# Transformer block: adaptive norm, sink attention, pooling mixer, gated MLP

A Trainium2 kernel in raw Bass, and a series of changes to it. Each change is traced through the code, then its result is given.

The kernel computes one block with hand-placed semaphores: each engine runs its own instruction stream, and `mm3` forms the projections and the MLP products from high and low parts in three matmuls. With two 512-token halves `NT` is 8, and the attention loop runs `it` from 0 to `NT + 1` as a pipeline: tile `it` is projected, tile `a = it - 1` is scored, and tile `z = it - 2` is attended and mixed. PSUM is one tensor `ps` of eight banks that the tensor engine fills and the scalar and vector engines empty; bank 2 takes Q, bank 3 the pooling branch, and bank 4 holds KV in columns 0 to 255 and two sums of squares in columns 256 and 257. `sum_squares(t)` makes those sums, raises `ssm_ps`, and `evac_ssm(t)` copies them out and raises `ssm_done`. `keep_busy` issues matmuls on `ones` into part of bank 2 and raises no semaphore.

## The inputs

The reference program's inputs, by name, type and shape:

~~~text
x: float32 [1, 1024, 1024]
c: float32 [1, 1024]
w_ada: float32 [1, 1024, 6144]
b_ada: float32 [1, 6144]
norm1_gain: float32 [1, 1024]
w_in: float32 [1, 1024, 1280]
q_gain: float32 [1, 64]
k_gain: float32 [1, 64]
attn_sinks: float32 [1, 8]
rel_bias_table: float32 [32, 8]
w_pool: float32 [1, 4, 128, 128]
pool_scale: float32 [1, 512]
attn_out_gain: float32 [1, 512]
pool_out_gain: float32 [1, 512]
w_out: float32 [1, 1024, 1024]
norm2_gain: float32 [1, 1024]
w_gate: float32 [1, 1024, 2816]
w_up: float32 [1, 1024, 2816]
w_down: float32 [1, 2816, 1024]
~~~

## The kernel

This version passes the check below. Parts that the changes do not touch are left out, as marked.

~~~python
import math
from contextlib import ExitStack
import numpy as np
import concourse.bass as bass
from concourse import mybir
ALU = mybir.AluOpType
ACT = mybir.ActivationFunctionType
AX = mybir.AxisListType
F32 = mybir.dt.float32
F32R = mybir.dt.float32r
P = 128
EPS = 1e-6
NEG = -1e30
CHUNK = 64
HD = 64
NQ = 8
NKV = 2
BUCKETS = 32
MAXDIST = 128
WINDOWS = (2, 4, 8, 16)
HALO = 16
def bucket_onehot():
# ... lines 23 to 32 left out
def first_tile_weights():
    t = np.arange(P)
    return np.stack([1.0 / np.minimum(t + 1, w) for w in WINDOWS]).astype(np.float32)
def build_program(nc, x, c, w_ada, b_ada, norm1_gain, w_in, q_gain, k_gain, attn_sinks, rel_bias_table,
                  w_pool, pool_scale, attn_out_gain, pool_out_gain, w_out, norm2_gain, w_gate, w_up,
                  w_down, identity, onehot, inv_count, out):
    SEQ, D = x.shape[1], x.shape[2]
    NT = SEQ // P
    KT = D // P
    QW = NQ * HD
    KVW = 2 * NKV * HD
    PW = D - QW
    IN = QW + KVW + PW
    NP = len(WINDOWS)
    NPR = NQ // 2
    F = w_gate.shape[2]
    NF = F // P
    NPAIR = NF // 2
    HALF = 512
    NH = D // HALF
    RING = 4
# ... lines 54 to 57 left out
    rel_dram = nc.dram_tensor("rel_scratch", (NQ, CHUNK, 3 * CHUNK), F32, kind="Internal").ap()
    mixed_dram = nc.dram_tensor("mixed_scratch", (NT, P, KT * P), F32, kind="Internal").ap()
    with ExitStack() as ctx:
        def sb(name, shape, dt=F32, at=None):
            return (at or ctx).enter_context(nc.sbuf_tensor(name, shape, dt))
        def sem(name):
            return ctx.enter_context(nc.semaphore(name))
# ... lines 65 to 84 left out
        def place(name, shape, offset, dt=F32):
            return nc.alloc_sbuf_tensor_at(name, shape, dt, offset=offset)
        def row_of(offset, *rows):
            made = []
            for name, shape in rows:
                made.append(place(name, shape, offset))
                offset += -(-math.prod(shape[1:]) * 4 // 32) * 32
            return made
        KB = 1024
        BASE = nc.sbuf_base
        RAW = BASE + 96 * KB
        XIN = RAW + 32 * KB
        MIX = XIN + 16 * KB
        GU = XIN + 32 * KB
# ... lines 99 to 150 left out
        ps = ctx.enter_context(nc.psum_tensor("ps", [P, 8, HALF], F32))
        def bank(b):
            return ps[:, b, :]
        def x_transposed(t, k):
            return ps[:, (6 if t == 1 else 0) + k // 4, k % 4 * P:(k % 4 + 1) * P]
        def bank4(b):
            return ps[:, b, :].rearrange("p (a b) -> p a b", a=4)
        C0, N1, N2, AO, PO, BA = 0, KT, 2 * KT, 3 * KT, 3 * KT + 4, 4 * KT
        QG = BA + 6 * KT
        KG = QG + 1
        NV = KG + 1
        SCALE1, SHIFT1, GATE1, SHIFT2, SCALE2, GATE2 = 1, 0, 2, 3, 4, 5
        BG = (GATE1, SCALE2, SHIFT2)
        ADA = (SCALE1, SHIFT1, *BG, GATE2)
        pieces = [(mm, k) for mm in BG for k in range(KT)]
        FOLDS = (3, 5, 5, 5, 5, 1, 0, 0)
        SCALED = ((), (), (), (), (), (0, 1, 2), (3, 4, 5), (6, 7))
        DVE_FIRST = ((0, 2, 4, 6, 7), tuple(range(KT)))
        SUMMED = {2: GATE1, 4: SCALE2, 6: SHIFT2}
# ... lines 170 to 216 left out
        q_chain, kv_chain, p_chain = sem("q_chain"), sem("kv_chain"), sem("p_chain")
        q_evac, kv_evac, p_evac = sem("q_evac"), sem("kv_evac"), sem("p_evac")
        sqqk_done = sem("sqqk_done")
        ssqk_done = sem("ssqk_done")
# ... lines 221 to 255 left out
        def out_banks(t, part):
            return 0 if part == 0 and t >= 2 else 2
        def piece_view(n):
            return stage[:, n % RING, :]
        def first_view(v, k):
            if v == 0:
                return ada_in_raw[:, k, :]
            return (ada_in_wi if k < KT // 2 else ada_in_ht)[:, k % (KT // 2), :]
        def piece_landed(eng, n):
            eng.wait_ge(stage_in[n % RING], 16 * (n // RING + 1))
# ... lines 266 to 286 left out
            def load_gu(f, first=False):
                if not first:
                    sp.wait_ge(gu_lo_done, 2 * f - 1)
                sp.dma_start(raw_g[:, :, :], wg_d[:, bass.ds(f * P, P)].rearrange("(k p) n -> p k n", p=P)
                             ).then_inc(rg_in, 16)
                if not first:
                    sp.wait_ge(gu_lo_done, 2 * f)
                sp.dma_start(raw_u[:, :, :], wu_d[:, bass.ds(f * P, P)].rearrange("(k p) n -> p k n", p=P)
                             ).then_inc(ru_in, 16)
            def load_down(p, first=False):
                if not first:
                    sp.wait_ge(wd_lo_done, 2 * p)
                sp.dma_start(raw_d[:, :, :], wd_d[bass.ds(p * 2 * P, 2 * P), :].rearrange("(q p) n -> p q n", p=P)
                             ).then_inc(rd_in, 16)
            def load_residual(b, t0, t1):
                sp.dma_start(x1[:, t0:t1, :], x_d[t0 * P:t1 * P, :].rearrange("(t p) d -> p t d", p=P)
                             ).then_inc(xres_in[b], 16)
            def load_mixed(t):
                sp.wait_ge(mixed_out, 16 * (t + 1))
                sp.dma_start(m_raw[:, :, t * P:(t + 1) * P], mixed_dram[t].rearrange("p (k t) -> p k t", k=KT)
                             ).then_inc(m_in_sem[t], 16)
# ... lines 308 to 338 left out
        def _(act):
# ... lines 340 to 355 left out
            def load_x(t):
                if t >= 2:
                    act.wait_ge(xn_done, t - 1)
                act.dma_start(x_st[:, t % 2, :], x_d[t * P:(t + 1) * P, :]).then_inc(x_in[t % 2], 16)
            def norm_x(t):
                act.wait_ge(x_in[t % 2], 16 * (t // 2 + 1))
                if t >= 2:
                    act.wait_ge(hlo_done, t - 1)
                xt = xn[:, t % 2, :]
                act.activation(xt, x_st[:, t % 2, :], ACT.Square, accum_out=ssx[:, t:t + 1]).then_inc(ssx_done, 1)
                act.wait_ge(rsx_done, t + 1)
                act.activation(xt, x_st[:, t % 2, :], ACT.Copy, scale=rsx[:, t:t + 1]).then_inc(xn_done, 1)
                if t + 2 < NT:
                    load_x(t + 2)
            def h_high(t):
                act.wait_ge(h_evac, t + 1)
                if t >= 2:
                    act.wait_ge(p_chain, t - 1)
                act.activation(ht_hi[:, t % 2].rearrange("p k t -> p (k t)"), xn[:, t % 2, :], ACT.Copy).then_inc(hhi_done, 1)
            def wi_high(j):
                act.wait_ge(wi_in[j], 16)
                act.activation(wi_hi[:, j, :], wi_raw[:, j, :], ACT.Copy).then_inc(wi_hi_done, 1)
            def h_rows_act(t, k0, k1):
                act.wait_ge(xT_done, t + 1)
                for k in range(k0, k1):
                    last = act.activation(xn[:, t % 2, k * P:(k + 1) * P], x_transposed(t, k), ACT.Identity,
                                          scale=a1[:, k:k + 1], bias=mod_col[:, 1, k:k + 1])
                last.then_inc(h_evac if k1 == KT else h0_first, 1)
# ... lines 384 to 417 left out
            def evac_pt(t, ch):
                act.wait_ge(pt_done, 2 * t + ch + 1)
                if t >= 1:
                    act.wait_ge(pv_done, 2 * (t - 1) + ch + 1)
                act.activation(pt_sb[:, ch], bank4(5 + ch), ACT.Copy).then_inc(pt_evac, 1)
            def evac_o(t, ch):
                act.wait_ge(pv_done, 2 * t + ch + 1)
                if t >= 1 and ch == 0:
                    act.wait_ge(mixed_out, 16 * t)
                    act.wait_ge(sqm_done, t)
                o = bank(ch).rearrange("p (r h q) -> p r h q", r=NPR, h=2)
                for h in range(2):
                    last = act.activation(mT[h * HD:(h + 1) * HD, 0:NPR, ch * CHUNK:(ch + 1) * CHUNK],
                                          o[h * HD:(h + 1) * HD, :, h, :], ACT.Copy)
                last.then_inc(o_evac, 1)
            def exps(a, ch):
                act.wait_ge(nmax_done, 2 * a + ch + 1)
                for r in range(NPR):
                    act.activation(s_sb[:, ch, r, :], s_sb[:, ch, r, :], ACT.Exp,
                                   bias=nmax[:, ch, r:r + 1], accum_out=rowsum[:, ch, r:r + 1])
                act.activation(sinkex[:, ch, :], sinkin[:, ch, :], ACT.Exp).then_inc(exp_done, 1)
            def evac_ssm(t):
                act.wait_ge(ssm_ps, t + 1)
                act.activation(ssm[:, t, :], bank(4)[:, KVW:KVW + 2], ACT.Copy).then_inc(ssm_done, 1)
            def split_m(t):
                act.wait_ge(m_in_sem[t], 16)
                tok = slice(t * P, (t + 1) * P)
                act.activation(h_hi[:, :, tok], m_raw[:, :, tok], ACT.Copy).then_inc(mhi_done, 1)
            def wo_high(k):
                act.wait_ge(wo_scaled, k + 1)
                act.activation(wo_hi[:, k, :], wo_raw[:, k, :], ACT.Copy).then_inc(wo_hi_done, 1)
            for it in range(NT + 2):
# ... lines 450 to 456 left out
                if it < NT:
                    act.wait_ge(q_chain, it + 1)
                    if it >= 1:
                        act.wait_ge(qkn_done, it)
                    act.activation(qkv[:, 0:QW], bank(2), ACT.Copy).then_inc(q_evac, 1)
                    if it >= 1:
                        act.wait_ge(ssqk_done, it)
                    act.wait_ge(q_evac, it + 1)
                    act.activation(sq_qk[:, 0:NQ, :].rearrange("p h d -> p (h d)"), qkv[:, 0:QW], ACT.Square)
                if 0 <= z:
# ... lines 467 to 546 left out
            def split_g(f, b):
                act.wait_ge(rg_in, 16 * f + 16)
                act.activation(wgu[b][0][:, :, :], raw_g[:, :, :], ACT.Copy).then_inc(gu_hi_done, 1)
            def split_u(f, b):
                act.wait_ge(ru_in, 16 * f + 16)
                act.activation(wgu[b][2][:, :, :], raw_u[:, :, :], ACT.Copy).then_inc(gu_hi_done, 1)
            def split_gu(f, b, first=False):
                if not first:
                    act.wait_ge(up_chain, 2 * (f - 1))
                split_g(f, b)
                split_u(f, b)
            def h2_high(t):
                act.wait_ge(h2_evac, t + 1)
                act.activation(h_hi[:, :, t * P:(t + 1) * P], xn2[t % 2][:, :].rearrange("p (k t) -> p k t", k=KT),
                               ACT.Copy).then_inc(h2hi_done, 1)
# ... lines 562 to 579 left out
            def split_down(p, first=False):
                if not first:
                    act.wait_ge(down_chain, 2 * NT * p)
                for q in range(2):
                    act.wait_ge(wd_scaled, 2 * p + q + 1)
                    act.activation(wd_hi[:, q, :], raw_d[:, q, :], ACT.Copy).then_inc(wd_hi_done, 1)
            def gated(f, par, q, n, first=False):
                act.wait_ge(gate_chain, 2 * f + n + 1)
                if not (first and n == 0):
                    act.wait_ge(actf_done, 2 * f + n)
                act.activation(silu_sb[:, :], bank(2 * n), ACT.Silu).then_inc(silu_done, 1)
                act.wait_ge(actf_done, 2 * f + n + 1)
                act.activation(act_hi[:, par, q, n * HALF:(n + 1) * HALF], act_f[:, :], ACT.Copy).then_inc(acthi_done, 1)
# ... lines 593 to 619 left out
        def _(pool):
            chain = [0]
            def link(ins):
                chain[0] += 1
                ins.then_inc(pool_chain, 1)
                pool.wait_ge(pool_chain, chain[0])
# ... lines 626 to 632 left out
            def rsqrt_mean(dst, mean, src, n, done):
                link(pool.tensor_scalar(mean, src, 1.0 / n, EPS, ALU.mult, ALU.add))
                pool.tensor_tensor(dst, mean, mhalf[:, 0:src.shape[-1]], ALU.pow).then_inc(done, 1)
            def rms_x(t):
                pool.wait_ge(ssx_done, t + 1)
                rsqrt_mean(rsx[:, t:t + 1], msx[:, t:t + 1], ssx[:, t:t + 1], D, rsx_done)
            def rms_mix(t):
                pool.wait_ge(ssm_done, t + 1)
                rsqrt_mean(rsm[:, t, :], msm[:, t, :], ssm[:, t, :], QW, rsm_done)
            def m_low(t):
                pool.wait_ge(mhi_done, t + 1)
                tok = slice(t * P, (t + 1) * P)
                pool.tensor_tensor(h_lo[:, :, tok], m_raw[:, :, tok], h_hi[:, :, tok].bitcast(F32),
                                   ALU.subtract).then_inc(mlo_done, 1)
# ... lines 647 to 650 left out
            for it in range(NT + 2):
                a, z = it - 1, it - 2
                if 0 <= a < NT:
# ... lines 654 to 658 left out
                    E = HALO + P
# ... lines 660 to 676 left out
            def low_part(f, b, s):
                pool.wait_ge(gu_hi_done, 2 * f + s + 1)
                pool.tensor_tensor(wgu[b][2 * s + 1][:, :, :], (raw_g, raw_u)[s][:, :, :],
                                   wgu[b][2 * s][:, :, :].bitcast(F32), ALU.subtract).then_inc(gu_lo_done, 1)
            def low_gu(f, b):
                low_part(f, b, 0)
                low_part(f, b, 1)
# ... lines 684 to 692 left out
            def scale_down(p):
                pool.wait_ge(rd_in, 16 * p + 16)
                for q in range(2):
                    pool.tensor_tensor(raw_d[:, q, :], raw_d[:, q, :], g2bc[:, :], ALU.mult).then_inc(wd_scaled, 1)
            def low_down(p):
                for q in range(2):
                    pool.wait_ge(wd_hi_done, 2 * p + q + 1)
                    pool.tensor_tensor(wd_lo[:, q, :], raw_d[:, q, :], wd_hi[:, q, :].bitcast(F32),
                                       ALU.subtract).then_inc(wd_lo_done, 1)
# ... lines 702 to 707 left out
            def pair_step(p, last=False):
                if not last:
                    low_gu(2 * p + 2, 0)
                scale_down(p)
                low_down(p)
                if not last:
                    low_gu(2 * p + 3, 1)
# ... lines 715 to 720 left out
            def link(ins):
                chain[0] += 1
                ins.then_inc(dve_chain, 1)
                dve.wait_ge(dve_chain, chain[0])
# ... lines 725 to 729 left out
            def small_vectors():
                dve.wait_ge(vcol_ps, 1)
                link(dve.tensor_copy(vcol[:, 0:NV], bank(7)[:, 0:NV]))
                dve.tensor_scalar(vcol[:, QG:QG + 1], vcol[:, QG:QG + 1], HD ** -0.5, None, ALU.mult).then_inc(vcol_done, 1)
                dve.tensor_copy(gmix[:, :], vcol[:, AO:AO + KT])
                dve.wait_ge(rel_ps, 1)
                dve.tensor_copy(rel_sb, bank(6)[0:NQ, 0:3 * CHUNK]).then_inc(rel_done, 1)
# ... lines 737 to 762 left out
            def fold_gate2(k):
                dve.wait_ge(g2_in[k % 3], 16 * (k // 3 + 1))
                if k == 0:
                    dve.tensor_scalar(g2_acc[:, :], g2_stage[:, 0, :], cact[:, 0, 0:1], None, ALU.mult).then_inc(g2_used, 1)
                    return
                dve.wait_ge(g2_used, k)
                dve.scalar_tensor_tensor(out=g2_acc[:, :], in0=g2_stage[:, k % 3, :], scalar=cact[:, 0, k:k + 1],
                                         in1=g2_acc[:, :], op0=ALU.mult, op1=ALU.add
                                         ).then_inc(g2_used if k < KT - 1 else g2_acc_done, 1)
            def take_gate2():
                dve.wait_ge(g2_red_done, 1)
                dve.wait_ge(gate_in, 32)
                for n in range(NH):
                    last = dve.tensor_tensor(g2bc[:, n * HALF:(n + 1) * HALF], g2bc[:, n * HALF:(n + 1) * HALF], bank(6 + n),
                                             ALU.add)
                last.then_inc(g2_done, 1)
# ... lines 779 to 792 left out
            def gain_columns(dst, idx, gain):
                link(dve.scalar_tensor_tensor(out=dst[:, :], in0=mod_col[:, idx, :], scalar=1.0,
                                              in1=vcol[:, gain:gain + KT], op0=ALU.add, op1=ALU.mult))
            def probs(a, ch):
                dve.wait_ge(exp_done, 2 * a + ch + 1)
                link(dve.tensor_tensor(den[:, ch, :], rowsum[:, ch, :], sinkex[:, ch, :], ALU.add))
                link(dve.reciprocal(rden[:, ch, :], den[:, ch, :]))
                dve.tensor_tensor(s_sb[:, ch], s_sb[:, ch], rden[:, ch, :].unsqueeze(2).broadcast_to([P, NPR, P]),
                                  ALU.mult).then_inc(prob_done, 1)
# ... lines 802 to 811 left out
            def scale_wo(it):
                for k in SCALED[it]:
                    dve.wait_ge(wo_in[k // 4], 16 * 4)
                    dve.scalar_tensor_tensor(out=wo_raw[:, k, :], in0=wo_raw[:, k, :], scalar=gmix[:, k:k + 1],
                                             in1=g1bc[:, :], op0=ALU.mult, op1=ALU.mult).then_inc(wo_scaled, 1)
            def wo_low(k):
                dve.wait_ge(wo_hi_done, k + 1)
                dve.tensor_tensor(wo_lo[:, k, :], wo_raw[:, k, :], wo_hi[:, k, :].bitcast(F32),
                                  ALU.subtract).then_inc(wo_lo_done, 1)
# ... lines 821 to 834 left out
            def h_rows(t):
                dve.wait_ge(xT_done, t + 1)
                for k in range(KT):
                    last = dve.tensor_scalar(xn[:, t % 2, k * P:(k + 1) * P], x_transposed(t, k), a1[:, k:k + 1],
                                             mod_col[:, 1, k:k + 1], ALU.mult, ALU.add)
                last.then_inc(h_evac, 1)
            def h_low(t):
                dve.wait_ge(hhi_done, t + 1)
                if t >= 2:
                    dve.wait_ge(p_chain, t - 1)
                dve.tensor_tensor(ht_lo[:, t % 2].rearrange("p k t -> p (k t)"), xn[:, t % 2, :],
                                  ht_hi[:, t % 2].rearrange("p k t -> p (k t)").bitcast(F32),
                                  ALU.subtract).then_inc(hlo_done, 1)
            def wi_low(j):
                dve.wait_ge(wi_hi_done, j + 1)
                dve.tensor_tensor(wi_lo[:, j, :], wi_raw[:, j, :], wi_hi[:, j, :].bitcast(F32),
                                  ALU.subtract).then_inc(wi_lo_done, 1)
            def h_low_first(half, high, done):
                dve.wait_ge(high, 1)
                ks = slice(half * KT // 2, (half + 1) * KT // 2)
                dve.tensor_tensor(ht_lo[:, 0, ks].rearrange("p k t -> p (k t)"), xn[:, 0, half * HALF:(half + 1) * HALF],
                                  ht_hi[:, 0, ks].rearrange("p k t -> p (k t)").bitcast(F32),
                                  ALU.subtract).then_inc(done, 1)
# ... lines 858 to 943 left out
                    for d in range(2):
                        last = dve.tensor_tensor(kn[:, :, d, :], kv,
                                                 rs_qk[:, NQ:].unsqueeze(2).broadcast_to([P, NKV, HD]), ALU.mult)
                    last.then_inc(qkn_done, 1)
                if 0 <= z:
                    dve.wait_ge(sqm_done, z + 1)
                    s = sq_m[:, :, :].rearrange("p (g k) t -> p g k t", g=2)
                    link(dve.tensor_tensor(s[:, :, 0:2, :], s[:, :, 0:2, :], s[:, :, 2:4, :], ALU.add))
                    if z >= 1:
                        dve.wait_ge(ssm_ps, z)
                    dve.tensor_tensor(sq_s[:, :, :], s[:, :, 0, :], s[:, :, 1, :], ALU.add).then_inc(sqs_done, 1)
                if it in SUMMED:
                    take(SUMMED[it], (0, 1))
                    if SUMMED[it] == SCALE2:
                        gain_columns(a2, 2, N2)
                if it < NT:
                    for n in range(sum(FOLDS[:it]), sum(FOLDS[:it + 1])):
                        fold(n)
                    if it < NT - 1:
                        scale_wo(it)
                if it == NT:
                    wo_low(6)
                    wo_low(7)
            def h2_rows(t):
                dve.wait_ge(x2T_done, t + 1)
                for k in range(KT):
                    last = dve.tensor_scalar(xn2[t % 2][:, k * P:(k + 1) * P], ps[:, 4 + k // 4, (k % 4) * P:(k % 4 + 1) * P],
                                             a2[:, k:k + 1], mod_col[:, 3, k:k + 1], ALU.mult, ALU.add)
                last.then_inc(h2_evac, 1)
                dve.wait_ge(h2hi_done, t + 1)
                tok = slice(t * P, (t + 1) * P)
                dve.tensor_tensor(h_lo[:, :, tok], xn2[t % 2][:, :].rearrange("p (k t) -> p k t", k=KT),
                                  h_hi[:, :, tok].bitcast(F32), ALU.subtract).then_inc(h2_done, 1)
            mixed_sum(0, 1)
            for t in range(1, NT):
                if t + 1 < NT:
                    mixed_sum(t + 1, 0)
                mixed_sum(t, 1)
                h2_rows(t - 1)
                if t <= KT // 2:
                    fold_gate2(2 * t - 2)
                    fold_gate2(2 * t - 1)
            h2_rows(NT - 1)
            take_gate2()
            def gated(f, par, q, n, first=False):
                dve.wait_ge(silu_done, 2 * f + n + 1)
                dve.wait_ge(up_chain, 2 * f + n + 1)
                if not first:
                    dve.wait_ge(actlo_done, 2 * f + n)
                dve.tensor_tensor(act_f[:, :], silu_sb[:, :], bank(2 * n + 1), ALU.mult).then_inc(actf_done, 1)
                dve.wait_ge(acthi_done, 2 * f + n + 1)
                tok = slice(n * HALF, (n + 1) * HALF)
                dve.tensor_tensor(act_lo[:, par, q, tok], act_f[:, :], act_hi[:, par, q, tok].bitcast(F32),
                                  ALU.subtract).then_inc(actlo_done, 1)
            def add_down(p):
                for j in range(NT * NH):
                    t, n = j // NH, j % NH
                    dve.wait_ge(down_chain, NT * NH * p + j + 1)
                    xt = x1[:, t, n * HALF:(n + 1) * HALF]
                    dve.tensor_tensor(xt, xt, bank(4 + j % 4), ALU.add).then_inc(down_evac, 1)
            def pair_step(p, par):
                for n in range(2):
                    gated(2 * p, par, 0, n)
                add_down(p - 1)
                for n in range(2):
                    gated(2 * p + 1, par, 1, n)
            gated(0, 0, 0, 0, first=True)
            gated(0, 0, 0, 1)
            gated(1, 0, 1, 0)
            gated(1, 0, 1, 1)
            with dve.Fori(0, (NPAIR - 1) // 2) as j:
                pair_step(2 * j + 1, 1)
                pair_step(2 * j + 2, 0)
            add_down(NPAIR - 1)
        @block.tensor
        def _(pe):
            def mm3(dst, s_hi, s_lo, m_hi, m_lo, start, stop):
                pe.matmul(dst, s_hi, m_hi, start=start, stop=False)
                pe.matmul(dst, s_hi, m_lo, start=False, stop=False)
                return pe.matmul(dst, s_lo, m_hi, start=False, stop=stop)
            def sum_partitions(order, banks):
                pe.wait_ge(ada_used, KT * (order - 1))
                for n, b in enumerate(banks):
                    last = pe.matmul(bank(b), ones[:, :], acc[:, order % 2, n * HALF:(n + 1) * HALF],
                                     start=True, stop=True)
                last.then_inc(red_done, 1)
            def sum_columns(order, b):
                pe.wait_ge(ada_used, KT * (order - 1))
                for k in range(KT):
                    last = pe.matmul(bank(b)[:, k:k + 1], acc[:, order % 2, k * P:(k + 1) * P], ones[:, 0:1],
                                     start=True, stop=True)
                last.then_inc(red_done, 1)
            pe.wait_ge(c_in, 32)
            pe.transpose(bank(3)[:, 0:KT], vrow[0:KT, :], ident[0:KT, 0:KT]).then_inc(c_ps, 1)
            def column_piece(v, b, k, start):
                pe.wait_ge(ada_in[v][k], 16)
                for m in range(KT):
                    pe.matmul(bank(b)[:, m:m + 1], first_view(v, k)[:, m * P:(m + 1) * P], cact[:, 0, k:k + 1],
                              start=start and m == 0, stop=False)
            def column_rest(v, b):
                pe.wait_ge(acc1_done, v + 1)
                for m in range(KT):
                    last = pe.matmul(bank(b)[:, m:m + 1], acc[:, v, m * P:(m + 1) * P], ones[:, 0:1],
                                     start=v == 1 and m == 0, stop=m == KT - 1)
                last.then_inc(red_done, 1)
            def sum_ada(order, banks):
                if ADA[order] == GATE1:
                    sum_partitions(order, banks)
                else:
                    sum_columns(order, banks[0])
            def transpose_x(t, z):
                pe.wait_ge(xn_done, t + 1)
                if t >= 2:
                    pe.wait_ge(h_evac, t)
                if z >= 0:
                    pe.wait_ge(o_evac, 2 * z + 2)
                for k in range(KT):
                    last = pe.transpose(x_transposed(t, k), xn[:, t % 2, k * P:(k + 1) * P], ident[:, :])
                last.then_inc(xT_done, 1)
            pe.wait_ge(cact_done, 1)
            column_piece(0, 4, 1, True)
            column_piece(0, 4, 3, False)
            column_piece(0, 4, 5, False)
            pe.wait_ge(vrow_in, 16 * 9)
            pe.transpose(bank(7)[:, 0:NV], vrow[0:NV, :], ident[0:NV, 0:NV]).then_inc(vcol_ps, 1)
            pe.wait_ge(table_in, 32)
            pe.matmul(bank(6)[0:NQ, 0:3 * CHUNK], table_sb, onehot_sb, start=True, stop=True).then_inc(rel_ps, 1)
            pe.wait_ge(set_pool, 1)
            column_rest(0, 4)
            transpose_x(0, -1)
            def keep_busy(n):
                for _ in range(n):
                    pe.matmul(bank(2)[:, 0:P], ones[:, :], ones[:, :], start=True, stop=True)
            keep_busy(16)
            column_rest(1, 5)
            pe.wait_ge(rel_done, 1)
            transpose_x(1, -1)
            keep_busy(10)
            pe.wait_ge(mod_done, 2)
            def project_first():
                pe.wait_ge(hlo0_first, 1)
                for k in range(KT):
                    if k == KT // 2:
                        pe.wait_ge(hlo_done, 1)
                    pe.wait_ge(wi_lo_done, k + 1)
                    for dst, cols, done in ((bank(2), slice(0, QW), q_chain),
                                            (bank(4)[:, 0:KVW], slice(QW, QW + KVW), kv_chain),
                                            (bank(3), slice(QW + KVW, IN), p_chain)):
                        last = mm3(dst, ht_hi[:, 0, k, :], ht_lo[:, 0, k, :], wi_hi[:, k, cols], wi_lo[:, k, cols],
                                   k == 0, k == KT - 1)
                        if k == KT - 1:
                            last.then_inc(done, 1)
            def project(t, dst, cols, done):
                b = t % 2
                for k in range(KT):
                    last = mm3(dst, ht_hi[:, b, k, :], ht_lo[:, b, k, :], wi_hi[:, k, cols], wi_lo[:, k, cols],
                               k == 0, k == KT - 1)
                last.then_inc(done, 1)
            def transpose_probs(t, ch):
                pe.wait_ge(prob_done, 2 * t + ch + 1)
                for r in range(NPR):
                    last = pe.transpose(bank4(5 + ch)[:, r, :], s_sb[:, ch, r, :], ident[:, :])
                last.then_inc(pt_done, 1)
            def attend(t, ch):
                pe.wait_ge(pt_evac, 2 * t + ch + 1)
                if ch == 0:
                    pe.wait_ge(v_done, t + 1)
                v = v_mix[:, t % 3] if ch == 0 else v_nat[:, t % 2]
                for g in range(NKV):
                    last = pe.matmul(bank(ch)[:, g * 2 * P:(g + 1) * 2 * P], v[:, g].rearrange("p a d -> p (a d)"),
                                     pt_sb[:, ch, 2 * g:2 * g + 2, :].rearrange("p r q -> p (r q)"),
                                     start=True, stop=True)
                last.then_inc(pv_done, 1)
            def pool_linear(t):
                pe.wait_ge(mixp_done, t + 1)
                pe.wait_ge(pT_evac, t + 1)
                pe.wait_ge(wpl_done, 1)
                for g in range(NP):
                    last = pe.matmul(bank4(7)[:, g, :], wpl[:, g, :], mix_p[:, g, :], start=True, stop=True)
                last.then_inc(y_done, 1)
            def sum_squares(t):
                pe.wait_ge(sqs_done, t + 1)
                pe.wait_ge(kv_evac, min(t + 3, NT))
                if t >= 1:
                    pe.wait_ge(ssm_done, t)
                for g in range(2):
                    last = pe.matmul(bank(4)[:, KVW + g:KVW + g + 1], sq_s[:, g, :], ones[:, 0:1], start=True, stop=True)
                last.then_inc(ssm_ps, 1)
            def out_chain(t, part):
                k0 = part * (KT // 2)
                for k in range(k0, k0 + KT // 2):
                    for n in range(NH):
                        tok = slice(t * P, (t + 1) * P)
                        col = slice(n * HALF, (n + 1) * HALF)
                        last = mm3(bank(out_banks(t, part) + n), h_hi[:, k, tok], h_lo[:, k, tok], wo_hi[:, k, col],
                                   wo_lo[:, k, col], k == k0, k == k0 + KT // 2 - 1)
                last.then_inc((oa_chain, op_chain)[part], 1)
            for it in range(NT + 2):
                a, z = it - 1, it - 2
                if it == NT + 1:
                    keep_busy(12)
                    pe.wait_ge(mlo_done, 1)
                    pe.wait_ge(wo_lo_done, KT // 2)
                    out_chain(0, 0)
                if it == 0:
                    project_first()
                elif it < NT:
                    pe.wait_ge(hlo_done, it + 1)
                    pe.wait_ge(q_evac, it)
                    project(it, bank(2), slice(0, QW), q_chain)
                if 0 <= z:
                    pool_linear(z)
                    transpose_probs(z, 0)
                    transpose_probs(z, 1)
                if it == NT:
                    pe.wait_ge(q_evac, NT)
                    keep_busy(6)
                if 0 <= a < NT:
                    pe.wait_ge(qkn_done, a + 1)
                    if a >= 1:
                        pe.wait_ge(pt_evac, 2 * a - 1)
                    for r in range(NPR):
                        last = pe.transpose(bank4(5)[:, r, :], qn[:, 2 * r:2 * r + 2, :].rearrange("p h d -> p (h d)"),
                                            ident[:, :])
                    last.then_inc(qT_done, 1)
                    pe.wait_ge(p_evac, a + 1)
                    if a >= 1:
                        pe.wait_ge(y_evac, a)
                    for g in range(NP):
                        last = pe.transpose(bank4(7)[:, g, :], p_sb[:, g * P:(g + 1) * P], ident[:, :])
                    last.then_inc(pT_done, 1)
                if it == NT + 1:
                    pe.wait_ge(mlo_done, 2)
                    pe.wait_ge(x1a_done, 1)
                    out_chain(1, 0)
                    sum_squares(z - 1)
                if 0 <= z and it != NT:
                    if it - 1 in SUMMED:
                        pe.wait_ge(mod_done, 2 + it // 2)
                    attend(z, 0)
                if 0 <= a < NT:
                    if a >= 1:
                        pe.wait_ge(pt_evac, 2 * a)
                    for g in range(NKV):
                        last = pe.transpose(bank(6)[:, g * P:(g + 1) * P], kn[:, g].rearrange("p a d -> p (a d)"),
                                            ident[:, :])
                    last.then_inc(kT_done, 1)
                if 0 <= z and it != NT:
                    attend(z, 1)
                if 1 <= z < NT - 2:
                    sum_squares(z - 1)
                if 1 <= it < NT:
                    pe.wait_ge(kv_evac, it)
                    project(it, bank(4)[:, 0:KVW], slice(QW, QW + KVW), kv_chain)
                if 1 <= it < NT - 1:
                    transpose_x(it + 1, z)
                if it == NT:
                    keep_busy(10)
                if 0 <= a < NT:
                    pe.wait_ge(qT_evac, a + 1)
                    pe.wait_ge(kT_evac, a + 1)
                    for ch in range(2):
                        for r in range(NPR):
                            own, other = a % 2, (3 - a % 2 if ch == 0 else 2 + a % 2)
                            kk = kT[:, r // 2, own:other + 1:other - own, :]
                            last = pe.matmul(bank4(5 + ch)[:, r, :], qbd[:, r, ch].rearrange("p h q -> p (h q)"),
                                             kk, start=True, stop=True)
                        last.then_inc(score_done, 1)
                if it == NT:
                    attend(z, 0)
                    attend(z, 1)
                    sum_squares(z - 1)
                if 1 <= it < NT:
                    pe.wait_ge(p_evac, it)
                    project(it, bank(3), slice(QW + KVW, IN), p_chain)
                if it in SUMMED:
                    pe.wait_ge(h_evac, min(it + 2, NT))
                    pe.wait_ge(o_evac, 2 * z + 2)
                    sum_ada(it // 2 + 1, (0, 1))
            pe.wait_ge(wo_lo_done, KT)
            pe.wait_ge(x1a_done, 2)
            out_chain(0, 1)
            sum_squares(NT - 1)
            def transpose_x2(t):
                pe.wait_ge(xn2_done, t + 1)
                if t >= 1:
                    pe.wait_ge(h2_evac, t)
                for k in range(KT):
                    last = pe.transpose(ps[:, 4 + k // 4, (k % 4) * P:(k % 4 + 1) * P], xn2[t % 2][:, k * P:(k + 1) * P],
                                        ident[:, :])
                last.then_inc(x2T_done, 1)
            pe.wait_ge(o_evac, 2 * NT)
            for t in range(1, NT):
                if t + 1 < NT:
                    pe.wait_ge(mlo_done, t + 2)
                    if t >= 2:
                        pe.wait_ge(x1a_done, t + 1)
                    out_chain(t + 1, 0)
                pe.wait_ge(x1_done, t)
                out_chain(t, 1)
                if t == 1:
                    pe.wait_ge(ssm_done, NT)
                transpose_x2(t - 1)
                if t == NT - 2:
                    pe.wait_ge(g2_acc_done, 1)
                    for n in range(NH):
                        last = pe.matmul(bank(6 + n), ones[:, :], g2_acc[:, n * HALF:(n + 1) * HALF], start=True, stop=True)
                    last.then_inc(g2_red_done, 1)
            def feature_block(f, b, first=False):
                for n in range(2):
                    tok = slice(n * HALF, (n + 1) * HALF)
                    for s, chain_done in ((0, gate_chain), (1, up_chain)):
                        if n == 0:
                            pe.wait_ge(gu_lo_done, 2 * f + s + 1)
                        if first:
                            pe.wait_ge(h2_done, NT // 2 if n == 0 else NT)
                            pe.wait_ge(x1a_done if n == 0 else x1_done, NT)
                        if not first:
                            pe.wait_ge((silu_done, actf_done)[s], 2 * (f - 1) + n + 1)
                        for k in range(KT):
                            last = mm3(bank(2 * n + s), wgu[b][2 * s][:, k, :], wgu[b][2 * s + 1][:, k, :],
                                       h_hi[:, k, tok], h_lo[:, k, tok], k == 0, k == KT - 1)
                        last.then_inc(chain_done, 1)
                        if first and n == 0 and s == 0:
                            transpose_x2(NT - 1)
            def down(p, par, first=False):
                pe.wait_ge(wd_lo_done, 2 * p + 2)
                for j in range(NT * NH):
                    t, n = j // NH, j % NH
                    if j in (0, NT * NH // 2):
                        pe.wait_ge(actlo_done, 4 * p + (3 if j == 0 else 4))
                    if first and j == 2:
                        pe.wait_ge(g2_done, 1)
                    if not first or j >= 4:
                        pe.wait_ge(down_evac, NT * NH * p + j - 3)
                    for q in range(2):
                        tok = slice(t * P, (t + 1) * P)
                        col = slice(n * HALF, (n + 1) * HALF)
                        last = mm3(bank(4 + j % 4), act_hi[:, par, q, tok], act_lo[:, par, q, tok],
                                   wd_hi[:, q, col], wd_lo[:, q, col], q == 0, q == 1)
                    last.then_inc(down_chain, 1)
            feature_block(0, 0, first=True)
            feature_block(1, 1)
            def pair_step(p, par, first=False):
                feature_block(2 * p, 0)
                down(p - 1, 1 - par, first)
                feature_block(2 * p + 1, 1)
            pair_step(1, 1, first=True)
            pair_step(2, 0)
            with pe.Fori(1, (NPAIR - 1) // 2) as j:
                pair_step(2 * j + 1, 1)
                pair_step(2 * j + 2, 0)
            down(NPAIR - 1, 0)
_INS = ["x", "c", "w_ada", "b_ada", "norm1_gain", "w_in", "q_gain", "k_gain", "attn_sinks", "rel_bias_table",
        "w_pool", "pool_scale", "attn_out_gain", "pool_out_gain", "w_out", "norm2_gain", "w_gate", "w_up", "w_down"]
def kernel(**inputs):
    import concourse.bacc as _bacc
    from concourse.bass_utils import run_bass_kernel_spmd as _run
    nc = _bacc.Bacc("TRN2", target_bir_lowering=False, num_devices=1, dynamic_dma_scratch_size=1024)
    arrays = {f"in_{n}": np.ascontiguousarray(inputs[n]) for n in _INS}
    arrays["in_identity"] = np.eye(P, dtype=np.float32)
    arrays["in_onehot"] = bucket_onehot()
    arrays["in_inv_count"] = first_tile_weights()
    args = [nc.dram_tensor(n, a.shape, mybir.dt.from_np(a.dtype), kind="ExternalInput").ap() for n, a in arrays.items()]
    shape = tuple(inputs["x"].shape)
    args.append(nc.dram_tensor("out", shape, F32, kind="ExternalOutput").ap())
    build_program(nc, *args)
    r = _run(nc, [arrays], core_ids=[0])
    return r.results[0]["out"]
~~~

## The check

Each version is built for the chip and then run in the instruction-level simulator with its race detector on. The run must end, and the outputs must be finite and agree with the reference within bounds. A version can fail by a data race (a PSUM bank conflict among them), a semaphore race, a deadlock, NaN or inf, wrong values, a read of memory that it has not written, or a refusal by the build. The simulator fills memory that was never written with NaN and refuses most reads of bytes that still belong to an earlier tile.

## Change 1, to the kernel above

~~~diff
--- before.py
+++ after.py
@@ -1190,15 +1190,11 @@
                     last.then_inc(kT_done, 1)
                 if 0 <= z and it != NT:
                     attend(z, 1)
-                if 1 <= z < NT - 2:
-                    sum_squares(z - 1)
                 if 1 <= it < NT:
                     pe.wait_ge(kv_evac, it)
                     project(it, bank(4)[:, 0:KVW], slice(QW, QW + KVW), kv_chain)
                 if 1 <= it < NT - 1:
                     transpose_x(it + 1, z)
-                if it == NT:
-                    keep_busy(10)
                 if 0 <= a < NT:
                     pe.wait_ge(qT_evac, a + 1)
                     pe.wait_ge(kT_evac, a + 1)
~~~

The change deletes the `sum_squares(z - 1)` call under `1 <= z < NT - 2` and the `keep_busy(10)` at `it == NT`. Two things are to be checked: whether every tile still gets the `ssm_ps` increment that `evac_ssm`, the vector engine and later `ssm_done` waits count on, and whether nothing depends on what `keep_busy(10)` wrote to `bank(2)` or on the time it took.

`last.then_inc(ssm_ps, 1)` stands in `sum_squares`. The calls left are `sum_squares(5)` at `it` = 8, `sum_squares(6)` at 9 and `sum_squares(7)` after the loop: three increments for eight tiles. `evac_ssm(0)` asks for 1 on the scalar engine, and `dve.wait_ge(ssm_ps, z)` asks for 1 at `it` = 3.

To reach `it` = 8, PE must pass `pe.wait_ge(qkn_done, a + 1)` at `it` = 5, which needs 5. VectorE raises the fifth in its iteration 4, behind its unmet wait of iteration 3. The scalar queue is strict FIFO (the Trainium skill, "TensorE: Matmul & The Clock Gate"), so `exps` and `norm_x` work queued behind `evac_ssm(0)` stops; `probs` then starves on `exp_done` and Pool's `rms_x` on `ssx_done`. All wait for a count PE gives only at `it` = 8, and there `sum_squares(5)` itself asks `ssm_done` for 5 with `ssm_ps` at 0.

`keep_busy(10)` raises nothing, and `out_chain(0, 0)` restarts `bank(2)` with `start=True`, so its removal is harmless. The missing increments deadlock the kernel.

Verdict: it deadlocks.

Result: the version deadlocked.

~~~text
DeadlockException: Deadlock detected!
simulate(): machine quiescent with 45 timeline(s) still parked — deadlock:
  core 0 I-1359: parked on SemWait { wait: SyncWait { sync_type: semaphore, id: 170, ant_name: Some("ssx_done"), wait_mode: sem_ge_imm, wait_value: Some(6), wait_reg: None }, receive_overhead_ns: 35 }
  core 0 I-1361: parked on DeviceAcquire { device: Engine { engine: Pool, component: WAIT_STAGE }, role: OTHER, parts: DeviceParts { mask: 65535, mode: 0 } }
  core 0 I-1363: parked on DeviceAcquire { device: Engine { engine: Pool, component: WAIT_STAGE }, role: OTHER, parts: DeviceParts { mask: 65535, mode: 0 } }
  core 0 I-1365: parked on DeviceAcquire { device: Engine { engine: Pool, component: WAIT_STAGE }, role: OTHER, parts: DeviceParts { mask: 65535, mode: 0 } }
[cut]
~~~

## Change 2, to the kernel above

~~~diff
--- before.py
+++ after.py
@@ -1141,7 +1141,6 @@
             for it in range(NT + 2):
                 a, z = it - 1, it - 2
                 if it == NT + 1:
-                    keep_busy(12)
                     pe.wait_ge(mlo_done, 1)
                     pe.wait_ge(wo_lo_done, KT // 2)
                     out_chain(0, 0)
@@ -1155,9 +1154,8 @@
                     pool_linear(z)
                     transpose_probs(z, 0)
                     transpose_probs(z, 1)
-                if it == NT:
-                    pe.wait_ge(q_evac, NT)
-                    keep_busy(6)
+                if 1 <= z < NT - 2:
+                    sum_squares(z - 1)
                 if 0 <= a < NT:
                     pe.wait_ge(qkn_done, a + 1)
                     if a >= 1:
@@ -1190,15 +1188,11 @@
                     last.then_inc(kT_done, 1)
                 if 0 <= z and it != NT:
                     attend(z, 1)
-                if 1 <= z < NT - 2:
-                    sum_squares(z - 1)
                 if 1 <= it < NT:
                     pe.wait_ge(kv_evac, it)
                     project(it, bank(4)[:, 0:KVW], slice(QW, QW + KVW), kv_chain)
                 if 1 <= it < NT - 1:
                     transpose_x(it + 1, z)
-                if it == NT:
-                    keep_busy(10)
                 if 0 <= a < NT:
                     pe.wait_ge(qT_evac, a + 1)
                     pe.wait_ge(kT_evac, a + 1)
~~~

The change moves `sum_squares(z - 1)` up to just after `transpose_probs(z, 1)` and removes three `keep_busy` calls and the `q_evac` wait at `it == NT`. Two things are to be checked: whether `sqs_done`, `kv_evac` and `ssm_done` can reach their counts without later tensor-engine work, and whether the last `q_evac` read of `bank(2)` stays ordered before `out_chain(0, 0)` writes it.

A call at the new place handles tile `t` = `it - 3`, for `it` = 3 to 7; sums 5, 6 and 7 stay where they were, so each tile is summed once. `sqs_done` needs `t + 1`, from VectorE adds on tile `t`, which `attend` and `pool_linear` finished in PE iteration `it - 1`; the guard `dve.wait_ge(ssm_ps, z)` there asks for `t`, raised by `sum_squares(t - 1)` in that iteration. `kv_evac` needs `it`, the copies of projections 0 to `it - 1`. `ssm_done` needs `t`, and `evac_ssm(t - 1)` waits for `ssm_ps` >= `t`. Every count rests on PE work already issued.

`out_chain(0, 0)` writes banks 2 and 3. The eighth copy out of `bank(2)` fills `qkv[:, 0:QW]` for tile 7, and the guard `act.wait_ge(qkn_done, it)` marks `qkn_done` as the end of that buffer's use. At `it` = 8 PE passes `pe.wait_ge(qkn_done, a + 1)` with 8, so the copy feeding that normalisation is finished. Bank 3 falls under `pe.wait_ge(p_evac, a + 1)`, also 8. Both banks are free.

Verdict: it passes the check.

Result: the version passed the check.

## Change 3, on top of change 2

~~~diff
--- before.py
+++ after.py
@@ -1193,6 +1193,8 @@
                     project(it, bank(4)[:, 0:KVW], slice(QW, QW + KVW), kv_chain)
                 if 1 <= it < NT - 1:
                     transpose_x(it + 1, z)
+                if it == NT:
+                    keep_busy(10)
                 if 0 <= a < NT:
                     pe.wait_ge(qT_evac, a + 1)
                     pe.wait_ge(kT_evac, a + 1)
~~~

The change adds `keep_busy(10)` back at `it == NT`, before the `qT_evac` and `kT_evac` waits, with no `q_evac` wait of its own. Two things are to be checked: whether the `qkn_done` wait orders the scalar engine's last read of `bank(2)` before these dummy writes, and whether `bank(2)[:, 0:P]` holds nothing still needed between there and `out_chain(0, 0)`.

The scalar engine's eighth read of `bank(2)` is `act.activation(qkv[:, 0:QW], bank(2), ACT.Copy).then_inc(q_evac, 1)` at its `it` = 7. Before such a copy it takes `act.wait_ge(qkn_done, it)`, since the previous tile's `qkv` is in use until `qkn_done` rises; the eighth `qkn_done` therefore closes the use of what the eighth copy wrote. On PE at `it` = 8, `a` is 7 and `pe.wait_ge(qkn_done, a + 1)` asks for 8 ahead of the `qn` transposes. The added `keep_busy(10)` stands after those transposes in the same stream, so its writes follow the copy through that wait.

Q of tile 7 has by then left the bank for `qkv` and `qn`. Projections into `bank(2)` run under `it < NT`, so none is open at `it` = 8, and the scores and both `attend` calls there use banks 5, 6, 0 and 1. The ten matmuls raise no semaphore. At `it` = 9 `out_chain(0, 0)` writes banks 2 and 3 with `start` true at `k == k0`, which overwrites the products of `ones`. Nothing needed is lost.

Verdict: it passes the check.

Result: the version passed the check.
